# A change to a kernel

A Trainium2 kernel in Tile. Each change is traced through the code before it is run; then its result is given, and at the end why.

## The inputs

From the reference program:

~~~python
D_MODEL = 1024
BATCH = 1
SEQ = 512
DEPTH = 1
D_BRANCH = 512
N_BRANCHES = 3
EPS = 1e-6
GMLP_CHUNK = 128
GMLP_GROUPS = 4
GMLP_GDIM = D_BRANCH // GMLP_GROUPS
GLA_HEADS = 4
GLA_DK = D_BRANCH // 2 // GLA_HEADS
GLA_DV = D_BRANCH // GLA_HEADS
GLA_GATE_RANK = 16
GLA_GATE_TAU = 16.0
GLA_CHUNK = 64
DSA_HEADS = 4
DSA_HDIM = D_BRANCH // DSA_HEADS
DSA_IDX_HEADS = 4
DSA_IDX_DIM = 64
DSA_QBLOCK = 128
DSA_TOPK_MAX = 256
N_BUCKETS = 32
MAX_DISTANCE = 128
N_GROUPS = 4
EXPERTS_PER_GROUP = 4
N_EXPERTS = N_GROUPS * EXPERTS_PER_GROUP
D_EXPERT = 256
TOPK_IN_GROUP = 2
IN_SIZES = (
    D_BRANCH, D_BRANCH,
    GLA_HEADS * GLA_DK, GLA_HEADS * GLA_DK,
    GLA_HEADS * GLA_DV, GLA_HEADS * GLA_DV,
    GLA_GATE_RANK,
    DSA_HEADS * DSA_HDIM, DSA_HEADS * DSA_HDIM, DSA_HEADS * DSA_HDIM,
    DSA_IDX_HEADS * DSA_IDX_DIM, DSA_IDX_DIM, DSA_IDX_HEADS,
    N_BRANCHES * D_MODEL,
)
N_IN = sum(IN_SIZES)
MIX_WIDTH = D_MODEL
HEAD_DIM = 64
NSA_HEADS = 8
CONV_K = 3
def setup_inputs(seed=0):
    out = dict(first_inputs(seed))
    for name, value in second_inputs(seed + 1).items():
        if name != "x":
            out[name + "_2"] = value
    return out
def setup_inputs(seed=0):
    import zlib
    import numpy as np
    out = dict(_drawn_inputs(seed))
    spreads = {}
    factors = {'gmlp_ln_g': 5.03,
     'gmlp_ln_b': 32.152,
     'gmlp_b_s': 3.288,
     'gla_b_gate': 6.562,
     'gla_norm_g': 3.509,
     'dsa_qnorm_g': 8.0,
     'dsa_knorm_g': 8.0,
     'rel_bias': 2.714,
     'b_branch_gate': 4.902,
     'b_group': 49.258,
     'b_router': 55.357}
    for name, (base, spread) in spreads.items():
        noise = np.random.default_rng([zlib.crc32(name.encode()), seed]).standard_normal(out[name].shape)
        drawn = base * np.exp(spread * noise) if base else spread * noise
        out[name] = __import__('jax').numpy.asarray(drawn.astype(out[name].dtype))
    for name, factor in factors.items():
        out[name] = (out[name] * factor).astype(out[name].dtype)
    return out
~~~

## The kernel

This version passes the check below. Parts that the changes do not touch are left out, as marked.

~~~python
import math
from contextlib import ExitStack
import numpy as np
import concourse.bass as bass
import concourse.tile as tile
from concourse import mybir
from concourse.masks import make_identity
F32 = mybir.dt.float32
F32R = mybir.dt.float32r
I32 = mybir.dt.int32
U8 = mybir.dt.uint8
AF = mybir.ActivationFunctionType
OP = mybir.AluOpType
AX = mybir.AxisListType
PSUM = bass.MemoryType.PSUM
S = 512
D = 1024
NT = 4
# ... lines 19 to 35 left out
RAW, RW = 4, 2
# ... lines 37 to 57 left out
NTMP = 5
NATMP = 8
NU = 24
# ... lines 61 to 68 left out
class Halves:
    def __init__(self, parts, half, k):
        self.parts, self.half, self.k = parts, half, k
    def __getitem__(self, ix):
        _, k, cs = ix
        return self.parts[k // self.half][:, k % self.half, cs]
class Kern:
# ... lines 76 to 79 left out
        self.const = self.pool("const", 1)
# ... lines 81 to 95 left out
    def pool(self, name, bufs, space=None, stack=None):
# ... lines 97 to 102 left out
    def t(self, pool, shape, dt=F32, tag="t", bufs=None):
        self.n += 1
        kw = {} if bufs is None else {"bufs": bufs}
        return pool.tile(shape, dt, tag=tag, name=f"{tag}_{self.n}", **kw)
# ... lines 107 to 112 left out
    def at(self, shape=(128, 512)):
        return self.t(self.psat, list(shape), tag="at")
# ... lines 115 to 127 left out
    def _issue(self, i, room=None):
# ... lines 129 to 133 left out
        at = self.rooms and self.count % (2 + len(self.rooms[0])) - 2
        self.roomof[i] = at
        self.done[key] = self.load(ap, k, n, self.rooms[0][at] if self.rooms and at >= 0 else None)
    def _split(self, i, room=None):
        key, ap, k, n, split = self.plan[i]
        raw = self.done[key]
        at = i % (2 + RW) - 2
# ... lines 141 to 158 left out
    def split_raw(self, raw, k, n, room=None, swap=False, key=None):
# ... lines 160 to 162 left out
        for q in range(2):
# ... lines 164 to 182 left out
            for x, (h, l) in zip(src, dst):
# ... lines 184 to 186 left out
                ins = eng.tensor_tensor(l, x, h.bitcast(F32), op=OP.subtract)
# ... lines 188 to 240 left out
    def constants(self):
        nc, A, const = self.nc, self.A, self.const
# ... lines 243 to 256 left out
    def columns(self, rows, tag):
# ... lines 258 to 260 left out
        at = 0
# ... lines 262 to 271 left out
        out, at = [], 0
# ... lines 273 to 419 left out
    def load_bias(self, eng, dst, scratch, after=None):
# ... lines 421 to 426 left out
    def after(self, ins, prev, sync=False):
        kind = mybir.DependencyClass.Sync if sync else mybir.DependencyClass.NoSync
        self.tc.add_manual_dep(ins.ins, prev.ins.name, mybir.DependencyInfo(kind, mybir.DependencyReason.DATA),
                               reason="order")
# ... lines 431 to 434 left out
    def page(self, dt=F32, tag="pg"):
        return self.t(self.pages, [128, 2048], dt, tag=tag)
    def tmp(self, tag="tmp", w=512, bufs=None):
        if tag == "tmp":
            bufs = NTMP
        return self.t(self.small, [128, w], tag=tag, bufs=bufs)
    def atmp(self):
        return self.tmp("atmp", bufs=NATMP)
    def start(self):
        nc, A, tc, ctx = self.nc, self.A, self.tc, self.ctx
        self.small = self.pool("small", 2)
        self.pages = self.pool("pages", NPAGES)
        self.lvp = self.pool("lvp", 2)
        self.mixp = self.const
        self.dram = ctx.enter_context(tc.tile_pool(name="dram", bufs=1, space=bass.MemoryType.DRAM))
        self.constants()
        self.plan_weights()
    def norm1(self):
# ... lines 453 to 455 left out
        one = lambda a: a.rearrange("(r p) -> r p", p=128)
# ... lines 457 to 463 left out
        for i in range(NT):
            junk = self.t(self.lvp, [128, 1024], tag="lv")
# ... lines 466 to 504 left out
        def do(step):
            a, _, k = step[1:].partition(".")
# ... lines 507 to 608 left out
    def load_x(self, eng, src):
        xv = src.rearrange("(i p) d -> p i d", p=128)
        x = []
        for q in range(2):
            pg = self.page()
            for j in range(2):
                x.append(pg[:, j * D:(j + 1) * D])
                eng.dma_start(x[-1], xv[:, 2 * q + j, :])
        return x
# ... lines 618 to 625 left out
    def gmlp_consts(self):
        nc, A = self.nc, self.A
        pg = self.page()
# ... lines 629 to 644 left out
    def small_unit(self):
        nc = self.nc
        nc.vector.memset(self.gaT, 1.0)
        pg = self.page()
        self.iq = pg[:, 0:1024].rearrange("p (c t) -> p c t", c=2)
        self.ikd = pg[:, 1024:1536]
        self.score0 = pg[:, 1536:2048]
# ... lines 652 to 661 left out
        pt = self.tp()
# ... lines 663 to 677 left out
    def topk(self):
        nc = self.nc
        pg = self.page()
        self.pen = [None, pg[:, 0:256], pg[:, 256:640], pg[:, 640:1152]]
        score = [None, self.score0, pg[:, 1152:1664], self.score0]
        for i in range(1, NT):
            n = (i + 1) * 128
            acc = score[i]
            for hd in range(4):
                b = 64 * (hd % 2)
                ps = self.at()
                nc.tensor.matmul(ps[:, :n], self.iq[b:b + 64, hd // 2, i * 128:(i + 1) * 128], self.ikd[b:b + 64, :n],
                                 start=True, stop=True)
                rt = self.atmp()
# ... lines 692 to 699 left out
            for _ in range(16):
# ... lines 701 to 706 left out
    def dsa_proj(self, h):
# ... lines 708 to 711 left out
        def evk(i, ps):
# ... lines 713 to 715 left out
            ssq = self.tmp("ssqk", 4, bufs=4)
            for hd in range(4):
                junk = self.tmp()[:, :128]
                nc.scalar.activation(junk, ktm[:, i, hd * 128:(hd + 1) * 128], AF.Square, accum_out=ssq[:, hd:hd + 1])
            rk = self.rstd(self.small, ssq, 128, 4, "rk")
            kv = ktm[:, i, :].rearrange("p (h d) -> p h d", h=4)
            nc.gpsimd.tensor_tensor(kv, kv, rk.unsqueeze(2).to_broadcast([128, 4, 128]), op=OP.mult)
# ... lines 723 to 766 left out
    def dsa_head(self, i, hd, wbias):
# ... lines 768 to 772 left out
        ps = self.at()
        nc.tensor.matmul(ps[:, :n], self.qT[:, hd, i * 128:n], self.kT[:, hd, :n], start=True, stop=True)
        lg = self.atmp()
        nc.vector.scalar_tensor_tensor(lg[:, :n], ps[:, :n], self.rq[:, 4 * hd + i:4 * hd + i + 1],
                                       wbias[:, hd, 384 - 128 * i:512], op0=OP.mult, op1=OP.add)
        nm = self.tmp("nm", 1, bufs=6)
        if i > 0:
            nc.vector.tensor_tensor(lg[:, :n], lg[:, :n], self.pen[i], op=OP.add)
        nc.vector.tensor_reduce(nm, lg[:, :n], axis=AX.X, op=OP.max, negate=True)
# ... lines 782 to 787 left out
        pt = self.tp()
        for j in range(i + 1):
            nc.tensor.transpose(pt[:, j * 128:(j + 1) * 128], lg[:, j * 128:(j + 1) * 128], self.ident)
        pT = self.atmp()
# ... lines 792 to 795 left out
    def dsa_out(self, i):
# ... lines 797 to 801 left out
        y = self.atmp()
        nc.vector.tensor_tensor(y.rearrange("p (h d) -> p h d", h=4), self.po.rearrange("p (h d) -> p h d", h=4),
                                rd.unsqueeze(2).to_broadcast([128, 4, 128]), op=OP.mult)
        pt = self.tp()
# ... lines 806 to 808 left out
    def gmlp(self, h, consts):
# ... lines 810 to 817 left out
        for i in range(NT):
# ... lines 819 to 826 left out
            nc.vector.tensor_scalar(v[:, i, :], v[:, i, :], mv[:, 0:1], r, op0=OP.subtract, op1=OP.mult)
# ... lines 828 to 845 left out
    def split_page(self, src):
        a, b = self.page(F32R), self.page(F32R)
        hs, ls = [], []
        for k in range(4):
            ks = slice(k * 512, (k + 1) * 512)
            self.split(a[:, ks], b[:, ks], src[:, ks])
            hs.append(a[:, ks])
            ls.append(b[:, ks])
        return hs, ls
    def branch(self, n, h, y, first, pump=5):
        nc = self.nc
        for u in range(4):
# ... lines 858 to 862 left out
            def evu(c, ps):
                m = self.merged[2 * u + c]
                if first:
# ... lines 866 to 876 left out
    def gla_masks(self):
        nc = self.nc
        mk = self.t(self.mixp, [128, 8, 128], U8, tag="glamask")
        for lv in range(7):
            m = 64 >> lv
# ... lines 882 to 890 left out
            nc.vector.tensor_copy(mk[:, lv, :], f)
        nc.vector.tensor_copy(mk[:, 7, :], self.ident)
        return mk
    def gla_proj(self, h):
# ... lines 895 to 903 left out
        ez = self.t(self.lvp, [128, 1024], tag="lv")
        ezv = ez.rearrange("p (i d) -> p i d", i=NT)
        mz = self.t(self.lvp, [128, 1024], tag="lv")
        mzv = mz.rearrange("p (i d) -> p i d", i=NT)
        for i in range(NT):
            ps = self.at()
# ... lines 910 to 917 left out
        for c in range(2):
            ps = self.at()
# ... lines 920 to 939 left out
    def gla_levels(self):
# ... lines 941 to 953 left out
        d = self.t(self.lvp, [128, 1024], tag="lv")
# ... lines 955 to 957 left out
        d = self.t(self.lvp, [128, 1024], tag="lv")
        dv = d.rearrange("p (a t) -> p a t", t=128)
        nc.vector.tensor_tensor(dv, ba[:, :, 127:128].to_broadcast([128, 8, 128]), ba, op=OP.subtract)
# ... lines 961 to 963 left out
        for lv in range(8):
            if lv < 7:
                m = 64 >> lv
                d = self.t(self.lvp, [128, 1024], tag="lv")
# ... lines 968 to 972 left out
                ref = b0[:, :, m - 1:m].to_broadcast([128, 512 // m, m])
                nc.gpsimd.tensor_tensor(d0, ref, b0, op=OP.subtract)
                nc.gpsimd.tensor_tensor(d1, b1, ref, op=OP.subtract)
# ... lines 976 to 982 left out
            for i in range(0, NT, 2):
                for par in range(2):
                    b = 64 * par
                    ps = self.at()
# ... lines 987 to 990 left out
                    nc.vector.copy_predicated(AT[:, i:i + 2, par::2, :],
                                              self.glamask[:, lv, :].unsqueeze(1).unsqueeze(1).to_broadcast([128, 2, 2, 128]),
                                              ps.rearrange("p (i h t) -> p i h t", i=2, h=2))
                yield
    def gla_scan(self):
# ... lines 996 to 1000 left out
        for q in range(2):
            s2 = self.t(self.lvp, [128, 1024], tag="lv")[:, :512].rearrange("p (c e) -> p c e", c=2)
            nc.gpsimd.memset(s2, 0.0)
            states.append(s2)
        for i in range(NT):
            tsl = slice(i * 128, (i + 1) * 128)
            po = self.t(self.pso, [128, 512], tag="po")
            for c in range(2):
                if st is not None:
                    nc.tensor.matmul(po[:, c * 256:(c + 1) * 256], self.qe[:, c, tsl], st[:, c, :], start=True, stop=False)
                for hd in (2 * c, 2 * c + 1):
                    hs = slice(hd * 128, (hd + 1) * 128)
                    nc.tensor.matmul(po[:, hs], self.AT[:, i, hd, :], self.gv[:, i, hs], start=st is None,
                                     stop=st is None or hd % 2 == 1)
            yield
            if i < NT - 1:
# ... lines 1017 to 1019 left out
                kdT = self.atmp()[:, :256]
                nc.scalar.copy(kdT, pt[:, :256])
                ps = self.at()
# ... lines 1023 to 1039 left out
            for hd in range(4):
                junk = self.atmp()[:, :128]
                nc.scalar.activation(junk, po[:, hd * 128:(hd + 1) * 128], AF.Square, accum_out=ssq[:, hd:hd + 1])
            r = self.rstd(self.small, ssq, 128, 4, "rso")
            y = self.atmp()
            yv = y.rearrange("p (h d) -> p h d", h=4)
            nc.vector.tensor_tensor(yv, po.rearrange("p (h d) -> p h d", h=4),
                                    r.unsqueeze(2).to_broadcast([128, 4, 128]), op=OP.mult)
# ... lines 1048 to 1054 left out
    def mixer(self):
# ... lines 1056 to 1059 left out
        one = lambda a: a.rearrange("(r p) -> r p", p=128)
# ... lines 1061 to 1063 left out
        self.hbgate = self.t(self.const, [128, 24], tag="hbgate")
# ... lines 1065 to 1071 left out
        self.bias2()
        gc = self.gmlp_consts()
        if GFIRST:
            ya = self.gmlp(h, gc)
        self.dsa_attend(wbias)
# ... lines 1077 to 1086 stand in the diff
        m0, m1 = self.page(), self.page()
        self.merged = [m[:, k * 512:(k + 1) * 512] for m in (m0, m1) for k in range(4)]
        self.branch(0, h, self.split_page(ya), True, GP1)
        self.drain_bg()
        self.gla_values(h, 0)
# ... lines 1092 to 1097 left out
        self.x = self.load_x(nc.gpsimd, A["x"][0])
        for j in range(8):
            nc.scalar.activation(mh[j], self.merged[j], AF.Copy, scale=0.5)
            nc.vector.scalar_tensor_tensor(ml[j], self.merged[j], 0.5, mh[j].bitcast(F32), op0=OP.mult, op1=OP.subtract)
        ra, rb = self.page(), self.page()
        gt1, self.s2r, self.sh2r, self.gt2r = ra[:, :D], ra[:, D:], rb[:, :D], rb[:, D:]
# ... lines 1104 to 1108 left out
        self.row_of(self.gt2r, self.modc[:, 40:48])
        self.mem = self.mem_prep()
        self.wo_route((mh, ml), gt1)
    def wo_route(self, act, gt1):
        nc = self.nc
        sw = self.tmp("sw", 20, bufs=1)
# ... lines 1115 to 1120 left out
        xs = self.tm_pages()
        ssq = self.tmp("ssq2", 2 * NT).rearrange("p (i h) -> p i h", h=2)
        self.L = self.t(self.const, [128, NT, 20], tag="L")
# ... lines 1124 to 1129 left out
        def turned(i, half):
# ... lines 1131 to 1134 left out
            hT = self.atmp()
            nc.scalar.copy(hT, pt)
            junk = self.tmp()
            nc.scalar.activation(junk, self.x[i][:, half * 512:half * 512 + 512], AF.Square,
                                 accum_out=ssq[:, i, half:half + 1])
            return hT
        first = []
        for u in range(2):
            unit = self.fetch(("wo", u))
            for i in range(NT):
                self.f1_tile(unit, act, i, lambda i, ps: evo(i, ps, u), 256)
                if u:
                    first.append(turned(i, 0))
        self.mem = self.mem_turn(self.mem)
        units = self.fetch(("wo", 2)), self.fetch(("wo", 3))
        for i in range(NT):
            for u in range(2):
                self.f1_tile(units[u], act, i, lambda i, ps: evo(i, ps, 2 + u), 256)
            hT = first[i], turned(i, 1)
            pl = self.at()
            for k in range(8):
                nc.tensor.matmul(pl[:, :20], hT[k // 4][:, k % 4 * 128:k % 4 * 128 + 128], self.wr[:, k, :], start=k == 0,
                                 stop=k == 7)
            s1 = self.tmp("ssqs", 1, bufs=4)
            nc.gpsimd.tensor_tensor(s1, ssq[:, i, 0:1], ssq[:, i, 1:2], op=OP.add)
# ... lines 1160 to 1166 stand in the diff
        nc, A, const = self.nc, self.A, self.const
        self.wr = self.t(const, [128, 8, 20], tag="wr")
        self.after(nc.vector.memset(self.wr, 0.0), self.started)
        self.fill(self.wr[:, :, 0:4], A["w_group"][0].rearrange("(k p) n -> p k n", p=128))
        self.fill(self.wr[:, :, 4:20], A["w_router"][0].rearrange("(k p) n -> p k n", p=128))
        self.br = self.t(const, [128, 20], tag="br")
        self.fill(self.br[:, 0:4], A["b_group"][0:1, :].to_broadcast([128, 4]))
        self.fill(self.br[:, 4:20], A["b_router"][0:1, :].to_broadcast([128, 16]))
        iot = self.t(const, [128, 132], I32, tag="ioti")
        nc.gpsimd.iota(iot[:, 0:128], pattern=[[1, 128]], base=0, channel_multiplier=0)
        nc.gpsimd.iota(iot[:, 128:132], pattern=[[128, 4]], base=0, channel_multiplier=1)
# ... lines 1178 to 1188 stand in the diff
        nc.vector.tensor_tensor(out, x, m, op=OP.is_ge)
        nc.vector.tensor_tensor(out, out, rev, op=OP.mult)
        mx = self.tmp("fm", shape[1])
        nc.vector.tensor_reduce(mx, out, axis=AX.X, op=OP.max)
        nc.vector.tensor_tensor(out, out, mx.unsqueeze(2).to_broadcast(shape), op=OP.is_equal)
    def route(self):
# ... lines 1195 to 1198 left out
        nc.vector.tensor_scalar(rev, self.iof[:, 0:4], -1.0, 4.0, op0=OP.mult, op1=OP.add)
        rv = rev.unsqueeze(1).to_broadcast(R4)
        work = [self.page()]
        def T(tag, *shape):
            w = int(np.prod(shape))
            t = work[0][:, :w]
            work[0] = work[0][:, w:]
            if len(shape) == 2:
                return t.rearrange("p (a b) -> p a b", b=shape[1])
            if len(shape) == 3:
                return t.rearrange("p (a b c) -> p a b c", b=shape[1], c=shape[2])
            return t
        bc = lambda x, s=R4: x.unsqueeze(2).to_broadcast(s)
        gm = T("gm", NT)
        gl = L[:, :, 0:4]
        nc.vector.tensor_reduce(gm, gl, axis=AX.X, op=OP.max)
        og = T("og", NT, 4)
        self.first_max(gl, bc(gm), rv, og, R4)
        eg = T("eg", NT, 4)
        nc.vector.tensor_tensor(eg, gl, bc(gm), op=OP.subtract)
        nc.scalar.activation(eg, eg, AF.Exp)
        pg_ = T("pgp", NT)
        nc.vector.tensor_reduce(pg_, eg, axis=AX.X, op=OP.add)
        nc.vector.reciprocal(pg_, pg_)
        prod = T("prod", NT, 4, 4)
        nc.vector.tensor_tensor(prod, L[:, :, 4:20].rearrange("p i (g e) -> p i g e", g=4),
                                og.unsqueeze(3).to_broadcast([128, NT, 4, 4]), op=OP.mult)
        sel = T("sel", NT, 4)
        nc.vector.tensor_reduce(sel, prod.rearrange("p i g e -> p i e g"), axis=AX.X, op=OP.add)
        m1, m2 = T("m1", NT), T("m2", NT)
        o1, o2 = T("o1", NT, 4), T("o2", NT, 4)
        nc.vector.tensor_reduce(m1, sel, axis=AX.X, op=OP.max)
        self.first_max(sel, bc(m1), rv, o1, R4)
        sel2 = T("sel2", NT, 4)
        nc.vector.scalar_tensor_tensor(sel2, o1, -3.0e38, sel, op0=OP.mult, op1=OP.add)
        nc.vector.tensor_reduce(m2, sel2, axis=AX.X, op=OP.max)
        self.first_max(sel2, bc(m2), rv, o2, R4)
# ... lines 1236 to 1243 stand in the diff
        nc.vector.tensor_tensor(w2, w1, d, op=OP.mult)
        O = []
        M = T("Mx", NT, 16)
        for c, o in enumerate((o1, o2)):
            oc = T(f"O{c}", NT, 4, 4)
            nc.vector.tensor_tensor(oc, og.unsqueeze(3).to_broadcast([128, NT, 4, 4]),
                                    o.unsqueeze(2).to_broadcast([128, NT, 4, 4]), op=OP.mult)
            O.append(oc.rearrange("p i g e -> p i (g e)"))
        nc.vector.tensor_tensor(M, O[0], O[1], op=OP.add)
        P = T("Px", 5, 16)
# ... lines 1254 to 1256 left out
        pr = self.at()
# ... lines 1258 to 1261 left out
        rank = T("rank", NT, 16)
        nc.vector.tensor_copy(rank.rearrange("p i e -> p (i e)"), pr[:, 0:64])
        cnt = T("cnt", 16)
        nc.vector.tensor_copy(cnt, pr[:, 64:80])
        def chunks(dst, src, op, a):
            nc.vector.tensor_scalar(dst, src, a, None, op0=op)
            for thr in (a + 128, a + 256):
                nc.vector.scalar_tensor_tensor(dst, src, float(thr), dst, op0=op, op1=OP.add)
        ch = T("chv", NT, 16)
        chunks(ch, rank, OP.is_ge, 128.0)
        nc.vector.scalar_tensor_tensor(rank, ch, -128.0, rank, op0=OP.mult, op1=OP.add)
        uc, sc_ = T("uc", 2, NT), T("sc", 2, NT)
        for c in range(2):
            t = T("pick", NT, 16)
            nc.vector.tensor_tensor(t, O[c], rank, op=OP.mult)
            nc.vector.tensor_reduce(sc_[:, c, :], t, axis=AX.X, op=OP.add)
        ov = T("ov", 16)
        chunks(ov, cnt, OP.is_gt, 128.0)
        hv = T("hv", 16)
# ... lines 1281 to 1283 left out
        hc = T("hc", 16)
# ... lines 1285 to 1287 left out
        vis, vh = T("vis", 16), T("vh", 16)
        nc.vector.tensor_tensor(vis, self.iof[:, 0:16], hc, op=OP.subtract)
        nc.vector.tensor_scalar(vh, hc, hc[:, 15:16], 15.0, op0=OP.subtract, op1=OP.add)
        nc.vector.tensor_tensor(vh, vh, vis, op=OP.subtract)
# ... lines 1292 to 1294 left out
        ev, ei = T("ev", 16, 16), T("ei", 16)
        nc.vector.tensor_tensor(ev, vis.unsqueeze(1).to_broadcast(V3), self.iof[:, 0:16].unsqueeze(2).to_broadcast(V3),
                                op=OP.is_equal)
        nc.gpsimd.tensor_tensor(ev, ev, self.iof[:, 0:16].unsqueeze(1).to_broadcast(V3), op=OP.mult)
        nc.vector.tensor_reduce(ei, ev, axis=AX.X, op=OP.add)
        self.visit = self.t(self.const, [128, 16], I32, tag="visit")
        nc.vector.tensor_copy(self.visit, ei)
        nc.vector.tensor_tensor(ov, ov, hv, op=OP.subtract)
        end = T("oend", 16)
        scan(end, ov)
        base = T("obase", 16)
        nc.vector.tensor_tensor(base, end, ov, op=OP.subtract)
        nc.vector.tensor_tensor(base, base, hv, op=OP.subtract)
        nc.vector.scalar_tensor_tensor(base, base, 17.0, vis, op0=OP.add, op1=OP.subtract)
        e3 = lambda x: x.unsqueeze(1).to_broadcast(E3)
        far, unit, more = T("far", NT, 16), T("unit", NT, 16), T("more", NT, 16)
        nc.vector.tensor_tensor(far, ch, e3(hv), op=OP.is_gt)
        nc.vector.scalar_tensor_tensor(unit, ch, 2.0, e3(hv), op0=OP.mult, op1=OP.mult)
        nc.vector.tensor_tensor(more, ch, unit, op=OP.subtract)
        nc.vector.tensor_tensor(more, more, e3(base), op=OP.add)
        nc.vector.tensor_tensor(more, more, far, op=OP.mult)
        nc.vector.tensor_tensor(unit, unit, more, op=OP.add)
        nc.vector.tensor_tensor(unit, unit, e3(vis), op=OP.add)
        for c in range(2):
# ... lines 1319 to 1326 stand in the diff
        tou = self.t(self.small, [128, 512], F32R, tag="atmp", bufs=NATMP)[:, :2 * NT * 24]
        tou = tou.rearrange("p (c i u) -> p c i u", c=2, i=NT)
# ... lines 1329 to 1343 stand in the diff
                                           self.iof[:, 0:6].unsqueeze(2).to_broadcast([128, 6, 16]), op=OP.is_le),
                   self.routed)
        nc.vector.tensor_reduce(eid[:, 0:6], ef, axis=AX.X, op=OP.add)
        nc.vector.tensor_scalar(eid[:, 0:6], eid[:, 0:6], 15.0, None, op0=OP.min)
        nc.vector.memset(eid[:, 6:7], 0.0)
        nc.vector.tensor_copy(eid[:, 7:8], end[:, 15:16])
        self.eidi = self.t(self.const, [128, 8], I32, tag="eidi")
        nc.vector.tensor_copy(self.eidi, eid)
    def gather(self, u, room=None):
        nc = self.nc
        hg = self.t(self.lvp, [128, 1024], tag="lv")
        nc.gpsimd.indirect_dma_start(out=hg, out_offset=None, in_=self.h2_d,
                                     in_offset=bass.IndirectOffsetOnAxis(ap=self.slots[:, u:u + 1], axis=0))
        pg = room or self.page(F32R)
        for half in range(2):
# ... lines 1359 to 1363 left out
            self.split(pg[:, o:o + 512], pg[:, 1024 + o:1024 + o + 512], pt)
        return [pg[:, k * 128:(k + 1) * 128] for k in range(8)], [pg[:, 1024 + k * 128:1024 + (k + 1) * 128] for k in range(8)]
# ... lines 1366 to 1372 left out
    def expert_up(self, hT, get):
        nc = self.nc
        hh, hl = hT
        ps = self.at()
# ... lines 1377 to 1385 left out
    def expert_down(self, u, a, get):
        nc = self.nc
        pt = self.tp()
        for k in range(2):
            nc.tensor.transpose(pt[:, k * 128:(k + 1) * 128], a[:, 256 + k * 128:256 + (k + 1) * 128], self.ident)
# ... lines 1391 to 1405 stand in the diff
        self.rooms = [[self.page(dt) for _ in range(q)] for q, dt in ((RAW, F32), (RW, F32R), (RW, F32R))]
# ... lines 1407 to 1412 stand in the diff
        def get(nm, v):
            key = uses.pop(0)
            assert key == (nm, v)
            if key not in live:
                again = [self.order[k] for k in live if k in uses]
# ... lines 1418 to 1423 left out
        before = None
# ... lines 1425 to 1438 left out
        with tc.If(rest > 0):
            ahead = range(self.order[("xd", UNITS[-1][1])] + 1, self.nextfetch)
            taken = [self.roomof[i] for i in ahead], [i % (2 + RW) - 2 for i in ahead]
            raws = [r for at, r in enumerate(self.rooms[0]) if at not in taken[0]]
            halves = [r for at, r in enumerate(zip(*self.rooms[1:])) if at not in taken[1]]
            hroom = self.page(F32R)
            cnt = [0]
            for u in range(18, NU):
                e = self.eid_value(self.eidi, u - 18)
                def get(nm):
                    cnt[0] += 1
                    w, k, n = {"xg": (srcs[0], 8, 256), "xu": (srcs[1], 8, 256), "xd": (srcs[2], 2, 1024)}[nm]
                    raw = self.load(w[:, bass.ds(e, 1)].rearrange("p o k n -> p (o k) n"), k, n, raws[cnt[0] % len(raws)])
                    return self.split_raw(raw, k, n, halves[cnt[0] % len(halves)] if halves else None)
# ... lines 1453 to 1471 stand in the diff
        n2 = A["norms_2"][0].rearrange("n (r p) -> (n r) p", p=128)
        one = lambda a: a.rearrange("(r p) -> r p", p=128)
        (nrm, self.g_mem, self.g_nsa, self.g_conv, cw, self.pe2) = self.columns(
            [n2, one(A["mem_norm_2"][0]), A["gn_nsa_2"][0].rearrange("(g j d) -> j g d", g=2, j=4), one(A["gn_conv_2"][0]),
             A["conv_w_2"][0].rearrange("k (r p) -> (k r) p", p=128),
             A["cmp_pe_2"][0].rearrange("(a two) d -> a (two d)", two=2)], "colB")
        self.nrm = [nrm[:, 8 * q:8 * q + 8] for q in range(6)]
        self.cw = [cw[:, 4 * q:4 * q + 4] for q in range(3)]
        self.w2 = {}
        for nm in ("k", "v"):
            self.w2[nm] = self.t(self.const, [128, 64], tag="cw2" + nm)
            self.fill(self.w2[nm], A[f"cmp_{nm}_w2_2"][0])
    def fm_add_square(self, S, src, first, eng=None):
        nc = self.nc
        eng = eng or nc.gpsimd
        if first:
            nc.scalar.activation(S, src, AF.Square)
        else:
            q = self.tmp()
            nc.scalar.activation(q, src, AF.Square)
            eng.tensor_tensor(S, S, q, op=OP.add)
    def fm_cols(self, parts):
        nc = self.nc
        pc = self.ms()
        for i in range(NT):
            for q, S in enumerate(parts):
                nc.tensor.matmul(pc[:, i:i + 1], S[:, i * 128:(i + 1) * 128], self.ones[:, 0:1], start=q == 0,
# ... lines 1499 to 1502 left out
    def fm_begin(self):
        self.fh, self.fl = self.act_pages()
        self.r, self.bc = self.tmp("rsf", 4), self.tmp("bc", bufs=1)
        self.fms = self.tmp("ssqx", 4)
# ... lines 1507 to 1512 stand in the diff
                for i in range(2):
                    o = k % 2 * 256 + i * 128
                    nc.tensor.transpose(pt[:, o:o + 128], self.x[2 * hf + i][:, k * 128:(k + 1) * 128], self.ident)
# ... lines 1516 to 1523 stand in the diff
        nc.gpsimd.tensor_scalar(r, self.fms[:, 2 * hf:2 * hf + 2], 1.0 / D, EPS, op0=OP.mult, op1=OP.add)
        nc.gpsimd.tensor_tensor(r, r, self.mhalf[:, :2], op=OP.pow)
        pb = self.ms()
        for i in range(2):
            dg = self.t(self.small, [128, 128], tag="dg", bufs=2)
# ... lines 1529 to 1534 stand in the diff
        for hf in range(2):
            hs = slice(hf * 256, hf * 256 + 256)
            for c in range(2):
                cs = slice(c * 128, (c + 1) * 128)
                for k in range(8):
                    self.mm3(ps[c][:, hs], wh[:, k, cs], wl[:, k, cs], self.fh[k][:, hs], self.fl[k][:, hs], k == 0, k == 7)
                evac(c, hf, ps[c])
            yield
    def add_branch(self, i, b, ssq):
        nc = self.nc
        s1 = self.tmp("ssqb", 1, bufs=4)
        nc.vector.tensor_tensor(s1, ssq[:, 0:1], ssq[:, 1:2], op=OP.add)
        r = self.rstd(self.small, s1, D, 1, "rsb")
        nc.vector.scalar_tensor_tensor(self.x[i], b, r, self.x[i], op0=OP.mult, op1=OP.add)
    def gain_row(self, n):
        g = self.t(self.lvp, [128, 1024], tag="lv")
        self.nc.gpsimd.dma_start(g, self.A["norms_2"][0, n:n + 1, :].to_broadcast([128, D]))
        return g
    def tm_pages(self):
        return [t for q in range(2) for pg in [self.page()] for t in (pg[:, :D], pg[:, D:])]
    def quarters(self, pg):
        return [pg[:, k * 512:(k + 1) * 512] for k in range(4)]
    def mem_prep(self):
        nc, A = self.nc, self.A
        mem = [self.t(self.lvp, [128, 1024], tag="lv") for _ in range(2)]
        ssq = self.tmp("ssqm", 4).rearrange("p (i h) -> p i h", h=2)
        for i in range(2):
            self.fill(mem[i], A["mem_2"][0, i * 128:(i + 1) * 128, :])
            for half in range(2):
                junk = self.tmp()
                nc.scalar.activation(junk, mem[i][:, half * 512:half * 512 + 512], AF.Square,
# ... lines 1566 to 1568 left out
        r = self.rstd(self.small, s1, D, 2, "rsm")
# ... lines 1570 to 1572 left out
    def mem_turn(self, mem):
# ... lines 1574 to 1576 left out
        for k in range(8):
# ... lines 1578 to 1582 left out
            nc.vector.scalar_tensor_tensor(ml[:, k, :], pt[:, :256], g, mh[:, k, :].bitcast(F32), op0=OP.mult, op1=OP.subtract)
        return mh, ml
    def mem_branch(self, mh, ml):
        nc = self.nc
        kv = self.t(self.const, [128, 1024], tag="late")
# ... lines 1588 to 1603 left out
    def compress(self, nm, src, out_k):
        nc = self.nc
        w1 = self.fetch("c1" + nm)
        acc = self.tmp()[:, :128]
        nc.vector.tensor_scalar(acc, w1[:, 0, :], self.pe2[:, 0:1], None, op0=OP.mult)
        for a in range(1, 16):
            nc.vector.scalar_tensor_tensor(acc, w1[:, a, :], self.pe2[:, a:a + 1], acc, op0=OP.mult, op1=OP.add)
# ... lines 1611 to 1614 left out
        ph = self.at()
        for a in range(16):
            rhs = src[:, :, 2 * a:2 * a + 481:16]
            nc.tensor.matmul(ph[:, :62].rearrange("p (g n) -> p g n", g=2), w1[:, a, :], rhs, start=a == 0, stop=a == 15)
# ... lines 1619 to 1622 left out
        w2 = self.w2[nm]
        if nm == "k":
            po = self.tp()
            for g in range(2):
                nc.tensor.matmul(po[64 * g:64 * g + 64, :31], w2, hid[:, 31 * g:31 * g + 31], start=True, stop=True)
            nc.vector.tensor_scalar(out_k, po[:, :31], 0.5, None, op0=OP.mult)
        else:
            po = self.tp()
            for g in range(2):
                nc.tensor.matmul(po[:31, 64 * g:64 * g + 64], hid[:, 31 * g:31 * g + 31], w2, start=True, stop=True)
            nc.vector.tensor_scalar(out_k, po[:31, :128], 0.5, None, op0=OP.mult)
    def nsa_proj(self, h, r, bc):
# ... lines 1635 to 1637 left out
        for nm in "kv":
            self.after(nc.gpsimd.memset(dup[nm][64:128, :, 511:512], 0.0), self.mark)
# ... lines 1640 to 1645 left out
        for _ in self.f2_halves(self.fetch("kvc"), lambda c, hf, ps: hf and evc(c, ps)):
            pass
        kh, pg = self.quarters(self.page(F32R)), self.page(F32R)
        self.after(nc.gpsimd.memset(pg.bitcast(F32), 0.0), self.mark)
        kl = self.quarters(pg)
        self.kh = {1: kh[:2], 2: kh[2:]}
        self.kl = {1: kl[:2], 2: kl[2:]}
        self.vsw = self.t(self.lvp, [128, 1024], tag="lv").rearrange("p (i d) -> p i d", i=NT)
        def keys(src, kh, kl):
            for g in range(2):
# ... lines 1656 to 1658 left out
                nc.vector.tensor_tensor(kl[g][own], src[own], kh[g][own].bitcast(F32), op=OP.subtract)
# ... lines 1660 to 1664 left out
        self.q2 = [self.quarters(self.page(F32R)) for _ in range(2)]
        kc = self.t(self.small, [128, 128], F32R, tag="kcs", bufs=1)
        self.after(nc.gpsimd.memset(kc.bitcast(F32), 0.0), self.mark)
        self.kh[0], self.kl[0] = (kc[:, 0:32], kc[:, 32:64]), (kc[:, 64:96], kc[:, 96:128])
        kcT = self.tmp("kcT", 32)
        self.vc = self.tmp("vc", 128, bufs=1)
        def evq(j, ps):
            t = self.tmp()
            nc.vector.tensor_tensor(t, ps, bc, op=OP.mult)
            for g in range(2):
# ... lines 1675 to 1677 left out
                (nc.gpsimd if g < QP else nc.vector).tensor_tensor(q[other], t[own], q[own].bitcast(F32), op=OP.subtract)
# ... lines 1679 to 1703 left out
    def coef(self, den, i, head, n, b):
        nc = self.nc
        cf = self.tmp("cf", 4, bufs=4)[:, :n]
# ... lines 1707 to 1714 left out
    def nsa_cmp(self, i, g, W):
        nc = self.nc
        ncm = 8 * (i + 1) - 1
        ps = self.at()
# ... lines 1719 to 1725 left out
        nc.vector.tensor_reduce(m, pcv, axis=AX.X, op=OP.max)
        nc.vector.tensor_scalar(m, m, -1.0e29, None, op0=OP.max)
        bc = lambda a: a.unsqueeze(2).to_broadcast([128, 4, ncm])
        nc.vector.tensor_tensor(pcv, pcv, bc(m), op=OP.subtract)
        nc.scalar.activation(pcv, pcv, AF.Exp, scale=0.125)
        den = self.tmp("denc", 4)
        nc.vector.tensor_reduce(den, pcv, axis=AX.X, op=OP.add)
        nc.vector.tensor_tensor(pcv, pcv, bc(self.coef(den, i, 4 * g, 4, 0)), op=OP.mult)
        self.pcv[g] = pcv
    def nsa_cmps(self, i, W):
# ... lines 1736 to 1743 left out
        for g in range(2):
# ... lines 1745 to 1747 left out
            pT.append(self.atmp())
# ... lines 1749 to 1752 left out
    def nsa_heads(self, i, g, pr, b, W, Wm):
# ... lines 1754 to 1757 left out
        den = self.tmp("den2", 2, bufs=4)
        both = self.at() if n <= 256 else None
        lgs = []
        for c in range(2):
            j = 2 * pr + c
            ps = self.at()[:, :n] if both is None else both[:, c * 256:c * 256 + n]
            self.logits(ps, g, j, tsl, b, slice(s0 * 128, i * 128 + 128))
            if both is None:
                lg = self.atmp()
            elif c == 0:
                lg2 = self.atmp()
# ... lines 1769 to 1771 left out
            nm = self.tmp("nm", 1, bufs=6)
            if b == 2 and i >= 2:
                nm0 = self.tmp("nm", 1, bufs=6)
# ... lines 1775 to 1784 left out
    def nsa_pair(self, i, pr, b, W, Wm):
# ... lines 1786 to 1798 left out
        for t in range(nt):
# ... lines 1800 to 1804 left out
            pT = self.atmp()
# ... lines 1806 to 1818 left out
        before = []
# ... lines 1820 to 1827 left out
    def nsa_out(self, i, mh, ml, sc):
# ... lines 1829 to 1833 left out
        sq = self.atmp()
        nc.scalar.activation(sq, po, AF.Square)
        pc = self.at()
        for j in range(4):
# ... lines 1838 to 1841 left out
            nc.vector.scalar_tensor_tensor(ml[j][:, tsl], po[:, js], gj, mh[j][:, tsl].bitcast(F32),
                                           op0=OP.mult, op1=OP.subtract)
        nc.vector.tensor_copy(sc[:, i:i + 1], pc[:, 0:1])
    def conv(self, h, bc):
        nc = self.nc
        oc = self.quarters(self.page())
        S = self.tmp()
        for u in range(2):
# ... lines 1850 to 1863 left out
            def evcb(c, ps):
                k = 2 * u + c
                nc.vector.tensor_tensor(oc[k], ps, oc[k], op=OP.mult)
                self.fm_add_square(S, oc[k], k == 0)
            for nm, ev in (("cc", evcc), ("cx", evcx), ("cb", evcb)):
                self.f2(self.fetch((nm, u)), h, ev, 2)
        return oc, S
    def mem_head(self, hd, ip):
# ... lines 1872 to 1874 left out
        ps = self.at()
# ... lines 1876 to 1878 left out
        nm = self.tmp("nm2", 2, bufs=4)
        nc.vector.tensor_reduce(nm, ps.rearrange("p (t m) -> p t m", t=2), axis=AX.X, op=OP.max, negate=True)
        nc.vector.tensor_scalar(nm, nm, 0.125, None, op0=OP.mult)
        p = self.atmp()
        den = self.tmp("den2", 2, bufs=4)
# ... lines 1884 to 1889 left out
        cf = self.tmp("cf", 4, bufs=4)[:, :2]
# ... lines 1891 to 1894 left out
        pt = self.tp()
# ... lines 1896 to 1899 left out
        pT = self.atmp()
# ... lines 1901 to 1904 left out
    def block2(self):
        nc, A = self.nc, self.A
        W = [self.page().rearrange("p (j x) -> p j x", j=4) for _ in range(2)]
        self.load_bias(nc.sync, [W[q // 4][:, q % 4, :] for q in range(8)], self.scr2, self.mark)
        wm = self.t(self.lvp, [128, 1024], tag="lv").rearrange("p (g j x) -> p g j x", g=2, j=4)
# ... lines 1910 to 1913 left out
        h, r, bc = (self.fh, self.fl), self.r, self.bc
# ... lines 1915 to 1919 left out
        oc, S = self.conv(h, bc)
        rc = self.rstd(self.small, self.fm_cols([S]), 512, 4, "rsc")
        cp = [self.page(F32R), self.page(F32R)]
        ch, cl = self.quarters(cp[0]), self.quarters(cp[1])
        for k in range(4):
            gk = self.g_conv[:, k:k + 1]
            nc.scalar.activation(ch[k], oc[k], AF.Copy, scale=gk)
            nc.vector.scalar_tensor_tensor(cl[k], oc[k], gk, ch[k].bitcast(F32), op0=OP.mult, op1=OP.subtract)
        hb = self.tm_pages()
# ... lines 1929 to 1932 left out
        self.x = self.load_x(nc.gpsimd, self.x_d)
        rn = self.rstd(self.small, sn, 512, 4, "rsn")
        g1 = self.gain_row(1)
        sb = self.tmp("ssqh", 8).rearrange("p (i u) -> p i u", u=2)
        def evn(i, ps):
            nc.vector.scalar_tensor_tensor(hb[i][:, us], ps, rn[:, i:i + 1], hb[i][:, us], op0=OP.mult, op1=OP.add)
            junk = self.tmp()
            nc.scalar.activation(junk, hb[i][:, us], AF.Square, accum_out=sb[:, i, u:u + 1])
# ... lines 1941 to 1944 left out
        for i in range(NT):
# ... lines 1946 to 1948 left out
            if i == 1:
                self.fm_begin()
                self.fm_half(self.nrm[2], 0, hb)
        bc = self.bc
        pg = self.page()
        self.mq = pg[:, :1024].rearrange("p (c t) -> p c t", c=2)
        def evq(c, hf, ps):
            hs = slice(hf * 256, hf * 256 + 256)
            nc.vector.tensor_tensor(self.mq[:, c, hs], ps[:, hs], bc[:, hs], op=OP.mult)
        qs = self.f2_halves(self.fetch("mq"), evq)
        next(qs)
        self.fm_half(self.nrm[2], 1, hb)
# ... lines 1961 to 1970 left out
        def mo(i):
            tsl = slice(i * 128, i * 128 + 128)
            yield
            for u in range(2):
# ... lines 1975 to 1978 left out
                junk = self.tmp()
# ... lines 1980 to 2027 left out
        def squares(i, half, dst):
            hs = slice(half * 512, half * 512 + 512)
            junk = self.tmp()
# ... lines 2031 to 2035 left out
        for i in range(NT):
# ... lines 2037 to 2044 left out
            for half, src in enumerate((y[i][:, :512], z)):
                hs = slice(half * 512, half * 512 + 512)
# ... lines 2047 to 2078 left out
~~~

## The check

Each version is built for the chip and then run in the instruction-level simulator with its race detector on. The run must end, and the outputs must be finite and agree with the reference within bounds. A version can fail by a data race, a semaphore race, a deadlock, NaN or inf, wrong values, a read of memory that it has not written, or a refusal by the build. The simulator fills memory that was never written with NaN and refuses most reads of bytes that still belong to an earlier tile. Tile gives a tile its slot at its first write; tiles of one tag take their slots in the order in which the code first writes them, while other ready work may be reordered; a deadlock over slots is found when the kernel is built.

## Change 1, to the kernel above

~~~diff
--- before.py
+++ after.py
@@ -1077,10 +1077,6 @@
         if not GFIRST:
             ya = self.gmlp(h, gc)
         self.gla_proj(h)
-        zero = self.t(self.lvp, [128, 1024], tag="lv")
-        nc.gpsimd.memset(zero, 0.0)
-        for u in range(18, NU):
-            nc.sync.dma_start(self.y_d[u * 128:(u + 1) * 128, :], zero)
         self.drain_bg()
         self.bg.append(self.gla_levels())
         self.pump(GP0)
@@ -1160,7 +1156,9 @@
             r = self.rstd(self.small, s1, D, 1, "rs2")
             nc.vector.scalar_tensor_tensor(self.L[:, i, :], pl[:, :20], r, self.br, op0=OP.mult, op1=OP.add)
             nc.vector.scalar_tensor_tensor(xs[i], xs[i], r, self.sh2r, op0=OP.mult, op1=OP.add)
+            nc.sync.dma_start(self.x_d[i * 128:(i + 1) * 128, :], self.x[i])
             nc.sync.dma_start(self.h2_d[i * 128:(i + 1) * 128, :], xs[i])
+        self.x = None
     def eid_value(self, table, u):
         return self.nc.sync.value_load(table[0:1, u:u + 1], min_val=0, max_val=15)
     def moe_consts(self):
@@ -1178,11 +1176,13 @@
         iof = self.t(const, [128, 132], tag="iof")
         nc.vector.tensor_copy(iof, iot)
         self.iof, self.tok = iof[:, 0:128], iof[:, 128:132]
+        nc.vector.tensor_scalar(self.tok, self.tok, 1.0, None, op0=OP.add)
+        self.none = self.t(const, [128, 1], tag="none")
+        nc.vector.tensor_scalar(self.none, iof[:, 128:129], float(S), None, op0=OP.add)
         self.stri = self.t(const, [128, 128], tag="stri")
         nc.gpsimd.affine_select(out=self.stri, in_=self.ones, pattern=[[1, 128]], compare_op=OP.is_gt,
                                 fill=0.0, base=0, channel_multiplier=-1)
         self.h2_d = self.dram.tile([S, D], F32, name="h2_d")
-        self.y_d = self.dram.tile([128 * NU, D], F32, name="y_d")
         self.x_d = self.dram.tile([S, D], F32, name="x_d")
     def first_max(self, x, m, rev, out, shape):
         nc = self.nc
@@ -1236,8 +1236,8 @@
         d = T("dd", NT)
         nc.vector.tensor_tensor(d, m2, m1, op=OP.subtract)
         nc.scalar.activation(d, d, AF.Exp)
-        self.w12 = self.t(self.const, [128, 2, NT], tag="w12")
-        w1, w2 = self.w12[:, 0], self.w12[:, 1]
+        w12 = T("w12", 2, NT)
+        w1, w2 = w12[:, 0], w12[:, 1]
         nc.vector.tensor_scalar(w1, d, 2.0, 2.0, op0=OP.mult, op1=OP.add)
         nc.vector.reciprocal(w1, w1)
         nc.vector.tensor_tensor(w1, w1, pg_, op=OP.mult)
@@ -1319,8 +1319,6 @@
             t = T("pick", NT, 16)
             nc.vector.tensor_tensor(t, O[c], unit, op=OP.mult)
             nc.vector.tensor_reduce(uc[:, c, :], t, axis=AX.X, op=OP.add)
-        self.rowi = self.t(self.const, [128, 2, NT], I32, tag="rowi")
-        nc.vector.scalar_tensor_tensor(self.rowi, uc, 128.0, sc_, op0=OP.mult, op1=OP.add)
         pt = self.ms()
         U4 = [128, 2, NT, 24]
         onu = T("onu", 2 * NT * 24).rearrange("p (c i u) -> p c i u", c=2, i=NT)
@@ -1329,15 +1327,26 @@
         nc.vector.tensor_tensor(onu, uc.unsqueeze(3).to_broadcast(U4),
                                 self.iof[:, :24].unsqueeze(1).unsqueeze(1).to_broadcast(U4), op=OP.is_equal)
         nc.vector.tensor_tensor(tou, onu, self.tok.unsqueeze(1).unsqueeze(3).to_broadcast(U4), op=OP.mult)
+        Rp = self.page(F32R)
         for c in range(2):
             for i in range(NT):
-                R = self.t(self.small, [128, 512], F32R, tag="atmp", bufs=NATMP)
-                at, to = R[:, :128], tou[:, c, i, :]
+                q = NT * c + i
+                at, to = Rp[:, q * 128:q * 128 + 128], tou[:, c, i, :]
                 (nc.gpsimd if c < RP else nc.vector).tensor_scalar(at, self.iof, sc_[:, c, i:i + 1], None, op0=OP.is_equal)
-                q = NT * c + i
                 nc.tensor.matmul(pt[:, :24], at, to, start=q == 0, stop=q == 2 * NT - 1)
         self.slots = self.t(self.const, [128, NU], I32, tag="slots")
-        self.routed = nc.vector.tensor_copy(self.slots, pt[:, :NU])
+        self.routed = nc.vector.tensor_scalar(self.slots, pt[:, :NU], 1.0, 1.0, op0=OP.max, op1=OP.subtract)
+        dest = T("dest", NU)
+        self.after(nc.vector.tensor_scalar(dest, pt[:, :NU], 0.0, self.none, op0=OP.is_equal, op1=OP.mult), self.routed)
+        self.dest = self.t(self.const, [128, NU], I32, tag="dest")
+        nc.vector.scalar_tensor_tensor(self.dest, pt[:, :NU], -1.0, dest, op0=OP.add, op1=OP.add)
+        nc.vector.tensor_tensor(onu, onu, w12.unsqueeze(3).to_broadcast(U4), op=OP.mult)
+        pw = self.at()
+        for q in range(2 * NT):
+            nc.tensor.matmul(pw[:, :NU], Rp[:, q * 128:q * 128 + 128].bitcast(F32), onu[:, q // NT, q % NT, :], start=q == 0,
+                             stop=q == 2 * NT - 1)
+        self.wslot = self.t(self.const, [128, NU], tag="wslot")
+        nc.vector.tensor_copy(self.wslot, pw[:, :NU])
         eid = T("eid", 8)
         ef = T("ef", 6, 16)
         self.after(nc.vector.tensor_tensor(ef, end.unsqueeze(1).to_broadcast([128, 6, 16]),
@@ -1391,15 +1400,16 @@
         aT = self.t(self.small, [128, 512], F32R, tag="tmp", bufs=NTMP)
         self.split(aT[:, :256], aT[:, 256:], pt[:, :256])
         wh, wl = get("xd")
+        y = self.yrows[u % 2]
         for half in range(2):
             py = self.mm()
             hs = slice(half * 512, half * 512 + 512)
             for k in range(2):
                 self.mm3(py, aT[:, k * 128:(k + 1) * 128], aT[:, 256 + k * 128:256 + (k + 1) * 128],
                          wh[:, k, hs], wl[:, k, hs], k == 0, k == 1)
-            y = self.tmp()
-            nc.vector.tensor_tensor(y, py, self.gt2r[:, hs], op=OP.mult)
-            nc.sync.dma_start(self.y_d[u * 128:(u + 1) * 128, hs], y)
+            nc.vector.scalar_tensor_tensor(y[:, hs], py, self.wslot[:, u:u + 1], self.gt2r[:, hs], op0=OP.mult, op1=OP.mult)
+        nc.gpsimd.indirect_dma_start(out=self.x_d, out_offset=bass.IndirectOffsetOnAxis(ap=self.dest[:, u:u + 1], axis=0),
+                                     in_=y, in_offset=None, bounds_check=S - 1, oob_is_err=False, compute_op=OP.add)
     def moe(self):
         nc, tc, A = self.nc, self.tc, self.A
         self.route()
@@ -1407,6 +1417,8 @@
         self.ahead, self.limit = RAW + 2, self.order[("xd", UNITS[-1][1])] + LIM
         self.hold = self.routed
         self.mem_branch(*self.mem)
+        yp = self.page()
+        self.yrows = yp[:, :D], yp[:, D:]
         hT = self.gather(UNITS[0][0])
         self.hold = None
         uses, live = self.moe_order(), {}
@@ -1453,19 +1465,10 @@
                 self.expert_down(u, self.expert_up(self.gather(u, hroom), get), get)
         self.rooms = self.limit = None
         self.fm_begin()
-        pgs = [self.page() for _ in range(NT)]
-        for i in range(NT):
-            for c in range(2):
-                nc.gpsimd.indirect_dma_start(out=pgs[i][:, c * D:c * D + D], out_offset=None, in_=self.y_d,
-                                             in_offset=bass.IndirectOffsetOnAxis(ap=self.rowi[:, c, i:i + 1], axis=0))
-        for i in range(NT):
-            for c in range(2):
-                self.mark = nc.vector.scalar_tensor_tensor(self.x[i], pgs[i][:, c * D:c * D + D], self.w12[:, c, i:i + 1],
-                                                           self.x[i], op0=OP.mult, op1=OP.add)
-            if i % 2:
-                self.fm_half(self.nrm[0], i // 2, [pg[:, :D] for pg in pgs])
-        for i in range(NT):
-            nc.gpsimd.dma_start(self.x_d[i * 128:(i + 1) * 128, :], self.x[i])
+        self.x = self.load_x(nc.sync, self.x_d)
+        junk = self.tm_pages()
+        for hf in range(2):
+            self.mark = self.fm_half(self.nrm[0], hf, junk)
         self.x = None
     def consts2(self):
         nc, A = self.nc, self.A
@@ -1507,6 +1510,7 @@
     def fm_half(self, g, hf, junk):
         nc = self.nc
         hs = slice(hf * 256, hf * 256 + 256)
+        first = None
         for kk in range(4):
             pt = self.at() if kk % 2 else self.tp()
             for k in (2 * kk, 2 * kk + 1):
@@ -1516,8 +1520,9 @@
             for k in (2 * kk, 2 * kk + 1):
                 pk = pt[:, k % 2 * 256:k % 2 * 256 + 256]
                 nc.scalar.activation(self.fh[k][:, hs], pk, AF.Copy, scale=g[:, k:k + 1])
-                nc.vector.scalar_tensor_tensor(self.fl[k][:, hs], pk, g[:, k:k + 1], self.fh[k][:, hs].bitcast(F32),
-                                               op0=OP.mult, op1=OP.subtract)
+                q = nc.vector.scalar_tensor_tensor(self.fl[k][:, hs], pk, g[:, k:k + 1], self.fh[k][:, hs].bitcast(F32),
+                                                   op0=OP.mult, op1=OP.subtract)
+                first = first or q
         for i in (2 * hf, 2 * hf + 1):
             nc.scalar.activation(junk[i], self.x[i], AF.Square, accum_out=self.fms[:, i:i + 1])
         r = self.r[:, 2 * hf:2 * hf + 2]
@@ -1529,6 +1534,7 @@
             nc.vector.tensor_scalar(dg, self.ident, r[:, i:i + 1], None, op0=OP.mult)
             nc.tensor.matmul(pb[:, i * 128:(i + 1) * 128], self.ones, dg, start=True, stop=True)
         nc.scalar.copy(self.bc[:, hs], pb[:, :256])
+        return first
     def f2_halves(self, unit, evac):
         wh, wl = unit
         ps = [self.mm(), self.mm()]
~~~

### Trace

1. The diff, in order.
- `mixer`: drops the `zero` tile (tag "lv") and six stores into `y_d`.
- `wo_route`: adds a sync DMA of `self.x[i]` into `x_d`; then `self.x = None`.
- `moe_consts`: `self.tok` becomes token+1; new `self.none` [128,1]; `y_d` goes.
- `route`: `w12` moves into the work page and `rowi` goes. `Rp` (one F32R page) replaces eight "atmp" tiles. `slots` gets a new formula; `dest` (scratch and const I32), `pw` (tag "at") and `wslot` are new.
- `expert_down`: `y` is half of page `yp`, weighted by `wslot`; an accumulating scatter into `x_d` replaces the stores.
- `moe`: allocates `yp`; the tail reloads x from `x_d`.
- `fm_half`: returns its first `fl` instruction.

2. Indices. `iota(iot[:, 128:132], pattern=[[128, 4]], ..., channel_multiplier=1)` gives 128i+p, so `tok` becomes 1..512. `self.none` reads `iof[:, 128:129]` after the in-place increment, so it is p+1+512 = p+513. Does that extra one break the empty slot? An occupied slot holding token t has pt = t+1. Then `slots` = max(t+1,1)-1 = t and `dest` = t+1-1+0 = t. An empty slot has pt = 0, so `slots` = 0 and `dest` = -1+p+513 = p+512. With `bounds_check=S - 1` = 511, every empty row (512..639) is out of bounds and dropped under `oob_is_err=False`. Token 0 and "empty" are now distinct, which the +1 is for.

3. Exactness. `tou` is F32R and now holds up to 512 rather than 511. 512 is a power of two, and the others need at most nine bits. The one-hot `at` is 0 or 1, and each slot has one contributor. The integer result stays as exact as before.

4. Weights. `w12 = T("w12", 2, NT)` is [128,2,4]; `w12.unsqueeze(3)` broadcasts to U4 = [128,2,4,24]. The in-place multiply on `onu` follows the read `tensor_tensor(tou, onu, ...)` on VectorE, and Tile tracks WAR. Then `pw` sums over q = 0..7, with lhsT `Rp[:, q*128:...]` bitcast to F32 and rhs `onu[:, q // NT, q % NT, :]`. For q = 0, 5, 7 this picks (0,0), (1,1), (1,3), matching the writer `q = NT * c + i`. The last column read is 1023, so the unwritten half of the 2048-column page is never touched. Both operands are fp32; `start=q == 0`, `stop=q == 7`.

5. Work-page width. The printed `T` calls: 188 columns through `w12`; 460 through `Px`; 620 through `uc`/`sc`; 828 through `vis`/`vh`; 1132 through `obase`; 1452 through the second picks; 1644 with `onu`; 1668 with `dest`; 1772 with `eid` and `ef`. 276 columns remain for any `T` calls in left-out lines, and the change adds 32. An overflow is not visible.

6. Operand legality. `tensor_scalar(self.slots, pt[:, :NU], 1.0, 1.0, ...)` has one PSUM input and a 4-byte SBUF output. The `dest` op mixes an immediate with a [P,1] SBUF scalar, as `vh` does. `scalar_tensor_tensor(self.dest, pt, -1.0, dest, ...)` and `(y[:, hs], py, wslot, gt2r)` each have one tensor in PSUM and one in SBUF, which the Trainium skill's PSUM page permits. Whichever engine `c < RP` picks reads `iof` and `sc_` and writes `Rp`, all SBUF.

7. The scatter. A GpSimd-issued accumulate is the form the Trainium skill's DMA page assigns to SWDGE. That page also warns that a repeated destination index within one DMA loses additions. Could unit u repeat a token? A unit serves one expert's block of 128 ranks, and o1 and o2 are disjoint because `sel2` masks the first maximum; each in-range index is therefore unique, and empty rows are dropped.

8. Two accumulates from different units can hit the same token, and the same page says an overlapping accumulate loses a write. All use `out=self.x_d`, the whole DRAM tile, so Tile's RAW/WAR/WAW tracking puts a completion wait between consecutive scatters. It likewise orders the four stores `self.x_d[i * 128:...] <- self.x[i]` before the first scatter, and the last one before `load_x(nc.sync, self.x_d)`. The hazard closes on Tile's semaphores, not on queue order.

9. Is x final when stored? In the last loop of `wo_route`, both `f1_tile` calls for tile i (u = 2, 3) come before `turned(i, 1)` and before the store. Left-out `evo` performs the update; the existing square sum of `self.x[i]` sits in the same place, so the bytes are complete there. No printed line reads `self.x` again before the reload.

10. Removed zero rows. Units 18..23 of `y_d` needed zeros because the old tail gathered by row. Nothing gathers from `y_d` now; a skipped unit adds nothing. For an unused slot the gather takes row 0 of `h2_d`, finite, and `wslot` is 0, so no NaN arises.

11. `yp` halves. Unit u writes `yrows[u % 2]` fully (hs 0:512, 512:1024) before the scatter reads it. The next unit of the same parity rewrites it under a tracked WAR. Inside `tc.If` the same tile is used; the following load waits through Tile, as the old gather of `y_d` did after writes inside the If.

12. Page slots. Before, the two x pages lived through `moe`; now they are released after the `x_d` stores. `Rp` lives only in `route`, `yp` through the experts: one page fewer during the experts. Tail: x 2 + `fh`/`fl` + junk 2, against 4 `pgs` + x 2 + `fh`/`fl`. NPAGES is left out, but likely no new wait points backwards: `Rp` needs pages whose readers precede it, and `yp` is first written in `expert_down` and released by the scatters that read it. Const growth is small.

13. Tail arithmetic. x + Σ w·(y·gt2r) equals the old x + w·(gt2r·y), up to order of rounding. `junk` has four [128,1024] views, indices 0..3, written only. `self.x` from `load_x` has four entries. `self.mark` is a VectorE instruction as before, used for ordering edges.

14. Forecast. No certain fault was found. The riskiest access is the accumulating scatter into `x_d` across units, closed by every scatter naming the same Dram tile `out=self.x_d`, and by the `dest` arithmetic that sends empties to 512+p. What remains uncertain is unseen page counts and builder handling of the accumulate. The version is expected to pass.

Verdict before the run: it passes the check (chance of passing: 79 in 100).

### Result

The version passed the check. It also gave the right result on a Trainium2 chip.

## Why change 1 passed

A near version was refused by the build:

~~~text
AssertionError: scalar_tensor_tensor: in0 lowers to [[132, 128], [0, 2], [1, 4], [0, 24]], which has 3 free dimensions of more than one element; the compiler back end takes at most two besides the partition dimension (contiguous dimensions merge: slice or rearrange the operand so that they do, or issue one scalar_tensor_tensor per outer index) (the compiler back end: "ScalarTensorTensor instruction requires 2D or 3D inputs")
  line 2065, in body: k.build()
  line 2060, in build: self.moe()
  line 1415, in moe: self.route()
  line 1328, in route: nc.vector.scalar_tensor_tensor(tou, self.tok.unsqueeze(1).unsqueeze(3).to_broadcast(U4), 1.0, onu,
~~~

From that version to this one:

~~~diff
--- before.py
+++ after.py
@@ -1177,6 +1177,7 @@
         nc.vector.tensor_copy(iof, iot)
         self.iof, self.tok = iof[:, 0:128], iof[:, 128:132]
+        nc.vector.tensor_scalar(self.tok, self.tok, 1.0, None, op0=OP.add)
         self.none = self.t(const, [128, 1], tag="none")
-        nc.vector.tensor_scalar(self.none, iof[:, 128:129], float(S + 1), None, op0=OP.add)
+        nc.vector.tensor_scalar(self.none, iof[:, 128:129], float(S), None, op0=OP.add)
         self.stri = self.t(const, [128, 128], tag="stri")
         nc.gpsimd.affine_select(out=self.stri, in_=self.ones, pattern=[[1, 128]], compare_op=OP.is_gt,
@@ -1326,6 +1327,5 @@
         nc.vector.tensor_tensor(onu, uc.unsqueeze(3).to_broadcast(U4),
                                 self.iof[:, :24].unsqueeze(1).unsqueeze(1).to_broadcast(U4), op=OP.is_equal)
-        nc.vector.scalar_tensor_tensor(tou, self.tok.unsqueeze(1).unsqueeze(3).to_broadcast(U4), 1.0, onu,
-                                       op0=OP.add, op1=OP.mult)
+        nc.vector.tensor_tensor(tou, onu, self.tok.unsqueeze(1).unsqueeze(3).to_broadcast(U4), op=OP.mult)
         Rp = self.page(F32R)
         for c in range(2):
~~~

What broke in the near version was the shape of an operand that builds the slot codes; the numbering of empty slots comes out the same in both versions. Slot codes must be token+1, so that 0 means empty. The near version added the 1 inside `nc.vector.scalar_tensor_tensor(tou, self.tok...to_broadcast(U4), 1.0, onu, ...)`. The build refused it: `in0` lowers to `[[132, 128], [0, 2], [1, 4], [0, 24]]`, three free dimensions, while this instruction takes at most two besides the partition. That rule comes from the message.

In the passing version `nc.vector.tensor_scalar(self.tok, self.tok, 1.0, None, op0=OP.add)` adds the 1 once, and a plain `tensor_tensor` with the same broadcast multiplies; the build accepted it. Since `self.none` then reads an already incremented column, its constant had to drop from `float(S + 1)` to `float(S)`. Either way it holds p+513, so an empty slot gets -1+p+513 = p+512, beyond `bounds_check=S - 1`, and a filled one gets its token.

The scatters all name `out=self.x_d`, so Tile's dependency tracking orders them, which the DMA page requires for accumulates on the same bytes. Within one scatter the live indices are unique, because a unit serves one expert.

The trace in hindsight. The forecast was right. Step 2 decided the slot arithmetic: `self.none` = p+513 and empties at 512..639 recount correctly. Steps 7 and 8 closed the accumulate. The column total of step 5 recounts to 1772, leaving 276.

Step 6 checked scalars and memories but not the free dimensions of the `tok` broadcast, the point on which the near version was refused; the `tensor_tensor` form was accepted. Step 10's "needed zeros because the old tail gathered by row" is a guess: `rowi` named only rows of assigned tokens.

Step 9 rested on left-out `evo`, step 12 on unseen page counts, and step 5 left room for any `T` calls in left-out lines. The result settles the builder's handling of the accumulate and the page slots.

To carry over. When a broadcast operand feeds `scalar_tensor_tensor`, count its free dimensions after contiguous ones merge: more than two is refused. If an addition is moved into the source tile to avoid this, recompute every constant derived from that tile afterwards.
